# A change to a kernel

A Trainium2 kernel in Tile for eight cores. Each change is traced through the code before it is run; then its result is given, and at the end why.

## The inputs

From the reference program:

~~~python
D_MODEL = 2048
BATCH = 1
SEQ = 256
DEPTH = 2
CHUNK = 64
N_META = 16
N_A_LAYERS = DEPTH // 2
N_B_LAYERS = DEPTH - N_A_LAYERS
SSD_EXPAND = 2
SSD_D_INNER = SSD_EXPAND * D_MODEL
SSD_HEADDIM = 64
SSD_HEADS = SSD_D_INNER // SSD_HEADDIM
SSD_GROUPS = 8
SSD_HEADS_PER_GROUP = SSD_HEADS // SSD_GROUPS
SSD_STATE = 128
SSD_CONV = 4
SSD_CONV_DIM = SSD_D_INNER + 2 * SSD_GROUPS * SSD_STATE
SSD_IN_DIM = SSD_D_INNER + SSD_CONV_DIM + SSD_HEADS
SB_HEAD_DIM = 128
SB_HEADS = D_MODEL // SB_HEAD_DIM
SB_WIDTH = SB_HEADS * SB_HEAD_DIM
Q_BLOCK = 128
FFN_HIDDEN = -(-8 * D_MODEL // (3 * 256)) * 256
EPS = 1e-6
kernel_name = "yoco_ssd_stickbreaking_hybrid"
_drawn_inputs = setup_float32
def setup_float32(seed: int = 0) -> dict:
    key = jax.random.key(0)
    ks = jax.random.split(key, 24)
    f32 = jnp.float32
    def nrm(k, shape, scale):
        return jax.random.normal(k, shape, f32) * scale
    x = nrm(ks[0], (BATCH, SEQ, D_MODEL), 1.0)
    meta_tokens = nrm(ks[1], (N_META, D_MODEL), 1.0)
    norm_mix = 1.0 + nrm(ks[2], (DEPTH, D_MODEL), 0.02)
    norm_ffn = 1.0 + nrm(ks[3], (DEPTH, D_MODEL), 0.02)
    ssd_in_proj = nrm(ks[4], (N_A_LAYERS, D_MODEL, SSD_IN_DIM), D_MODEL ** -0.5)
    ssd_conv_w = nrm(ks[5], (N_A_LAYERS, SSD_CONV, SSD_CONV_DIM), SSD_CONV ** -0.5)
    ssd_conv_b = nrm(ks[6], (N_A_LAYERS, SSD_CONV_DIM), 0.02)
    dt0 = jnp.exp(jax.random.uniform(ks[7], (N_A_LAYERS, SSD_HEADS), f32,
                                     math.log(1e-3), math.log(1e-1)))
    ssd_dt_bias = dt0 + jnp.log(-jnp.expm1(-dt0))
    ssd_a_log = jnp.log(jax.random.uniform(ks[8], (N_A_LAYERS, SSD_HEADS), f32, 1.0, 16.0))
    ssd_d = 1.0 + nrm(ks[9], (N_A_LAYERS, SSD_HEADS), 0.02)
    ssd_norm = 1.0 + nrm(ks[10], (N_A_LAYERS, SSD_D_INNER), 0.02)
    ssd_out_proj = nrm(ks[11], (N_A_LAYERS, SSD_D_INNER, D_MODEL), SSD_D_INNER ** -0.5)
    kv_norm = 1.0 + nrm(ks[12], (D_MODEL,), 0.02)
    w_kv = nrm(ks[13], (D_MODEL, 2 * SB_WIDTH), D_MODEL ** -0.5)
    sb_w_q = nrm(ks[14], (N_B_LAYERS, D_MODEL, SB_WIDTH), D_MODEL ** -0.5)
    sb_w_o = nrm(ks[15], (N_B_LAYERS, SB_WIDTH, D_MODEL), SB_WIDTH ** -0.5)
    ffn_gate_up = nrm(ks[16], (DEPTH, D_MODEL, 2 * FFN_HIDDEN), D_MODEL ** -0.5)
    ffn_down = nrm(ks[17], (DEPTH, FFN_HIDDEN, D_MODEL), FFN_HIDDEN ** -0.5)
    final_norm = 1.0 + nrm(ks[18], (D_MODEL,), 0.02)
    return {"x": x, "meta_tokens": meta_tokens, "norm_mix": norm_mix, "norm_ffn": norm_ffn,
            "ssd_in_proj": ssd_in_proj, "ssd_conv_w": ssd_conv_w, "ssd_conv_b": ssd_conv_b,
            "ssd_dt_bias": ssd_dt_bias, "ssd_a_log": ssd_a_log, "ssd_d": ssd_d,
            "ssd_norm": ssd_norm, "ssd_out_proj": ssd_out_proj, "kv_norm": kv_norm,
            "w_kv": w_kv, "sb_w_q": sb_w_q, "sb_w_o": sb_w_o, "ffn_gate_up": ffn_gate_up,
            "ffn_down": ffn_down, "final_norm": final_norm}
def setup_float32(seed=0):
    import zlib
    import numpy as np
    out = dict(_drawn_inputs(seed))
    spreads = {}
    factors = {'norm_ffn': 3.654,
     'ssd_d': 4.469,
     'ssd_norm': 3.376,
     'kv_norm': 19.421,
     'final_norm': 8.083}
    for name, (base, spread) in spreads.items():
        noise = np.random.default_rng([zlib.crc32(name.encode()), seed]).standard_normal(out[name].shape)
        drawn = base * np.exp(spread * noise) if base else spread * noise
        out[name] = __import__('jax').numpy.asarray(drawn.astype(out[name].dtype))
    for name, factor in factors.items():
        out[name] = (out[name] * factor).astype(out[name].dtype)
    return out
def setup_inputs():
    return {k: jnp.asarray(v).astype(jnp.bfloat16) for k, v in setup_float32(0).items()}
~~~

## The kernel

This version passes the check below. Parts that the changes do not touch are left out, as marked.

~~~python
from contextlib import ExitStack
import ml_dtypes
import numpy as np
import concourse.bass as bass
from concourse import mybir
BF = mybir.dt.bfloat16
FH = mybir.dt.float16
F32 = mybir.dt.float32
AF = mybir.ActivationFunctionType
ALU = mybir.AluOpType
AX = ("core_a", "core_b", "hbm")
GROUPS = [list(range(8))]
EPS = 1e-6
L = 272
HALVES = ((0, 144), (144, 128))
CHUNKS = ((0, 16), (16, 128), (144, 128))
def input_shard_spec():
    return {
        "norm_ffn": (None, AX),
                "final_norm": (AX,),
        "ssd_norm": (None, AX),
        "ssd_d": (None, AX),
        "ssd_dt_bias": (None, AX),
        "ssd_a_log": (None, AX),
        "ssd_out_proj": (None, None, AX),
        "sb_w_q": (None, None, AX),
        "sb_w_o": (None, None, AX),
        "ffn_down": (None, None, AX),
    }
def const_table():
    i = np.arange(128)
    r, c = i[:, None], i[None, :]
    mats = [
        (r == c),
        (r <= c),
        (r > c),
        -(r >= c).astype(np.float32),
        (r < c),
        np.where(r >= c, -1e30, 0.0),
        np.full((128, 128), 1.0 / 2048.0),
        np.full((128, 128), -1.0),
        np.full((128, 128), 1.0),
    ]
    return np.concatenate([np.asarray(m, np.float32) for m in mats], axis=1).astype(
        ml_dtypes.bfloat16
    )
def kernel(tc, ins, outs):
    nc = tc.nc
    with ExitStack() as es:
        es.enter_context(tc.manual_schedule(engines={getattr(mybir.EngineType, e) for e in ("PE", "SP", "Activation", "DVE", "Pool")}))
        _body(tc, nc, ins, outs[0], es)
def _body(tc, nc, ins, out, es):
    V, S, P, T, SP = nc.vector, nc.scalar, nc.gpsimd, nc.tensor, nc.sync
    wp = es.enter_context(tc.sbuf_pool(name="wp", bufs=1))
    cp = es.enter_context(tc.sbuf_pool(name="cp", bufs=1))
    ap_ = es.enter_context(tc.sbuf_pool(name="act", bufs=1))
    pm = es.enter_context(tc.psum_pool(name="pm", bufs=4))
    pq = es.enter_context(tc.psum_pool(name="pq", bufs=4))
    early = ExitStack()
    tp = early.enter_context(tc.sbuf_pool(name="early", bufs=1))
    front = ExitStack()
    fp = front.enter_context(tc.sbuf_pool(name="front", bufs=1, side="right"))
    def acc():
        return pm.tile([128, 512], F32, name="ps_mm", tag="mm")
    def sm():
        return pq.tile([128, 512], F32, name="ps_sm", tag="sm")
    epst = cp.tile([128, 1], F32, name="epst")
    V.memset(epst[:], EPS)
    def ln_set():
        S.preload_act_table_set("natural_log_exp_and_others")
    def tanh_set():
        S.preload_act_table_set("exp_and_others")
    def rsqrt(dst, src, scale=1.0):
        S.activation(dst, src, AF.Ln, bias=epst[0 : dst.shape[0], :], scale=scale)
        S.activation(dst, dst, AF.Exp, scale=-0.5)
    def dep(later, earlier):
        tc.add_manual_dep(
            later.ins, earlier.ins.name,
            mybir.DependencyInfo(mybir.DependencyClass.Sync, mybir.DependencyReason.DATA),
            reason="weight pacing",
        )
    hist = []
    def wload(dst, src, pace=3):
        d = SP.dma_start(out=dst, in_=src)
        if pace and len(hist) >= pace:
            dep(d, hist[-pace])
        hist.append(d)
    blk = {}
    def open_block(outs, n):
        close_block()
        st = ExitStack()
        cc = st.enter_context(tc.collective(replica_groups=GROUPS, shared_outs=outs, sems=n))
        blk.update(st=st, cc=cc, k=0)
    def close_block():
        if blk.get("st"):
            blk["st"].close()
            blk["st"] = None
    def send(items):
        cc, k0 = blk["cc"], blk["k"]
        blk["k"] += len(items)
        incs = []
        for k, (d, s_, dims) in enumerate(items):
            f, r = dims.split(" ", 1)
            pat = f"R {dims} -> S {f} R {r}" if f != "1" else f"R p {r} -> S (R p) {r}"
            incs.append(cc.remote_dma_broadcast_einops(d, s_, remote_sem=cc.sems[k0 + k], repeat=pat))
        for k, (d, _, _) in enumerate(items):
            cc.wait_inc(cc.sems[k0 + k], incs[k], acquire=[d])
    xin = wp.tile([128, 3, 2048], BF, name="xin", tag="wgu1")
    xm, xt = xin[0:16, 2, :], xin[:, 0:2, :]
    SP.dma_start(out=xt[:, 0, :], in_=ins["x"][0, 0:128, :])
    SP.dma_start(out=xt[:, 1, :], in_=ins["x"][0, 128:256, :])
    SP.dma_start(out=xm, in_=ins["meta_tokens"][:, :])
    pid = SP.partition_id()
    gpid = P.partition_id()
    warm = fp.tile([128, 512], BF, name="warm", tag="pre")
    V.memset(warm[:], 0.0)
    pw = sm()
    for _ in range(14):
        T.matmul(pw[:], warm[:, 0:128], warm[:], start=True, stop=True)
    ln_set()
    ctab = nc.inline_tensor(const_table(), name="consts")
    ctv = ctab[:, :].rearrange("p (a f) -> p a f", f=128)
    cst = cp.tile([128, 9, 128], BF, name="cst")
    S.dma_start(out=cst[:, 0, :], in_=ctv[:, 0, :])
    IDN, TRI, U, NL, SU, NEG, MEAN, NONE, ONES = (cst[:, i, :] for i in range(9))
    stk = cp.tile([24, 128], BF, name="stk")
    stm = cp.tile([16, 128], BF, name="stm")
    stl = cp.tile([80, 128], BF, name="stl")
    def rows(ap):
        return ap.rearrange("(a p) -> a p", p=128)
    cw, cb = ins["ssd_conv_w"], ins["ssd_conv_b"]
    S.dma_start(out=stm[:], in_=rows(ins["norm_mix"][0, :]))
    for k in range(4):
        P.dma_start(out=stk[4 * k : 4 + 4 * k, :], in_=rows(cw[0, k, bass.ds(gpid * 512, 512)]))
    P.dma_start(out=stk[16:20, :], in_=cw[0, :, bass.ds(gpid * 128 + 4096, 128)])
    P.dma_start(out=stk[20:24, :], in_=cw[0, :, bass.ds(gpid * 128 + 5120, 128)])
    dtb = cp.tile([128, 8], BF, name="dtb")
    alog = cp.tile([128, 8], BF, name="alog")
    dsk = cp.tile([128, 4], BF, name="dsk")
    dv = ins["ssd_d"][0:1, :].rearrange("o (i h) -> o h i", h=2)
    with nc.allow_non_contiguous_dma(reason="8 head scalars"):
        P.dma_start(out=dsk[0:64, :], in_=dv[:, 0, :].to_broadcast([64, 4]))
        P.dma_start(out=dsk[64:128, :], in_=dv[:, 1, :].to_broadcast([64, 4]))
    cbr = cp.tile([1, 6, 128], BF, name="cbr")
    P.dma_start(
        out=cbr[:, 0:4, :], in_=cb[0:1, bass.ds(gpid * 512, 512)].rearrange("o (a p) -> o a p", p=128)
    )
    P.dma_start(out=cbr[:, 4, :], in_=cb[0:1, bass.ds(gpid * 128 + 4096, 128)])
    P.dma_start(out=cbr[:, 5, :], in_=cb[0:1, bass.ds(gpid * 128 + 5120, 128)])
    xo = fp.tile([128, 2, 256], BF, name="xo")
    xom = fp.tile([16, 256], BF, name="xom")
    P.dma_start(
        out=xo[:], in_=ins["x"][0, :, bass.ds(gpid * 256, 256)].rearrange("(t p) c -> p t c", p=128)
    )
    P.dma_start(out=xom[:], in_=ins["meta_tokens"][:, bass.ds(gpid * 256, 256)])
    gfin = cp.tile([128, 256], BF, name="gfin")
    P.dma_start(out=gfin[:], in_=ins["final_norm"][:].unsqueeze(0).to_broadcast([128, 256]))
    ip = ins["ssd_in_proj"][0].rearrange("(k p) c -> p k c", p=128)
    w_bc = wp.tile([128, 16, 264], BF, name="w_bc", tag="wbc")
    w_x = wp.tile([128, 16, 512], BF, name="w_x", tag="wx")
    w_z = wp.tile([128, 16, 512], BF, name="w_z", tag="wz")
    for q in range(4):
        ks = slice(4 * q, 4 * q + 4)
        wload(w_x[:, ks, :], ip[:, ks, bass.ds(pid * 512 + 4096, 512)], 0)
        if q == 1:
            SP.dma_start(out=w_bc[:, :, 256:264], in_=ip[:, :, bass.ds(pid * 8 + 10240, 8)])
            SP.dma_start(out=dtb[:], in_=ins["ssd_dt_bias"][0:1, :].to_broadcast([128, 8]))
            SP.dma_start(out=alog[:], in_=ins["ssd_a_log"][0:1, :].to_broadcast([128, 8]))
            SP.dma_start(out=cst[:, 1:9, :], in_=ctv[:, 1:9, :])
    for q in range(2):
        ks = slice(8 * q, 8 * q + 8)
        wload(w_bc[:, ks, 0:128], ip[:, ks, bass.ds(pid * 128 + 8192, 128)], 0)
    for q in range(2):
        ks = slice(8 * q, 8 * q + 8)
        wload(w_bc[:, ks, 128:256], ip[:, ks, bass.ds(pid * 128 + 9216, 128)], 0)
    for q in range(4):
        ks = slice(4 * q, 4 * q + 4)
        wload(w_z[:, ks, :], ip[:, ks, bass.ds(pid * 512, 512)], 0)
    SP.dma_start(out=stl[0:4, :], in_=ins["norm_ffn"][:, :].rearrange("l (a p) -> (l a) p", p=128))
    SP.dma_start(out=stl[4:8, :], in_=rows(ins["ssd_norm"][0, :]))
    SP.dma_start(out=stl[32:48, :], in_=rows(ins["kv_norm"][:]))
    SP.dma_start(out=stl[64:80, :], in_=rows(ins["norm_mix"][1, :]))
    w_out = wp.tile([128, 8, 4, 256], BF, name="w_out")
    wo_ = ins["ssd_out_proj"][0].rearrange("(r i p) c -> p r i c", i=4, p=128)
    for q in range(4):
        rs = slice(2 * q, 2 * q + 2)
        wload(w_out[:, rs], wo_[:, rs], 3)
    GC = ((0, 256), (256, 448))
    def load_gu(layer, gi):
        src = ins["ffn_gate_up"][layer].rearrange("(k p) c -> p k c", p=128)
        c0, cn = GC[gi]
        w = wp.tile([128, 16, 2, cn], BF, name=f"w_gu{layer}{gi}", tag=f"wgu{gi}")
        nq = 2 + 2 * gi
        for q in range(nq):
            ks = slice(16 // nq * q, 16 // nq * (q + 1))
            wload(w[:, ks, 0, :], src[:, ks, bass.ds(pid * 704 + c0, cn)])
            wload(w[:, ks, 1, :], src[:, ks, bass.ds(pid * 704 + 5632 + c0, cn)])
        return w
    def load_dn(layer, gate=None, gate3=None):
        w = dp.tile([128, 8, 6, 256], BF, name=f"w_dn{layer}", tag="wdn", bufs=1)
        src = ins["ffn_down"][layer].rearrange("(r f) c -> f r c", f=704)
        for i in range(5):
            wload(w[:, :, i, :], src[i * 128 : i * 128 + 128])
            if i == 0 and gate is not None:
                dep(hist[-1], gate)
            if i == 3 and gate3 is not None:
                dep(hist[-1], gate3)
        wload(w[0:64, :, 5, :], src[640:704])
        return w
    idf = cp.tile([128, 128], F32, name="idf")
    idh = cp.tile([128, 128], FH, name="idh")
    onef = cp.tile([8, 128], F32, name="onef")
    V.memset(onef[:], 1.0 / 2048.0)
    onr = cp.tile([1, 144], FH, name="onr")
    V.memset(onr[:], 1.0)
    gv = cp.tile([128, 80], F32, name="gv")
    gssd = cp.tile([128, 4], F32, name="gssd")
    dgd = tp.tile([128, 4, 128], BF, name="dgd")
    dskf = cp.tile([128, 4], F32, name="dskf")
    aneg = cp.tile([128, 8], F32, name="aneg")
    ss0 = cp.tile([128, 3, 2], F32, name="ss0")
    V.memset(ss0[:], 1.0)
    junk = fp.tile([128, 2048], BF, name="junk", tag="dgc")
    def square_v(dst, src, jk):
        V.scalar_tensor_tensor(jk, src, 1.0, src, op0=ALU.mult, op1=ALU.mult, accum_out=dst)
    def square_s(dst, src, jk):
        S.activation(jk, src, AF.Square, accum_out=dst)
    SQ = 1408
    r0 = cp.tile([128, 3], F32, name="r0")
    xn, xnm = xt.bitcast(FH), xm.bitcast(FH)
    def sq_row(dst, src, n):
        square_s(dst[:, 0:1], src[:, 0:SQ], junk[0:n, 0:SQ])
        square_v(dst[:, 1:2], src[:, SQ:], junk[0:n, SQ:])
    def norm_row(j, src, dst, n):
        sq_row(ss0[0:n, j, :], src, n)
        V.tensor_tensor(r0[0:n, j : j + 1], ss0[0:n, j, 0:1], ss0[0:n, j, 1:2], op=ALU.add)
        rsqrt(r0[0:n, j : j + 1], r0[0:n, j : j + 1], 1.0 / 2048.0)
        V.tensor_scalar(dst, src, r0[0:n, j : j + 1], None, op0=ALU.mult)
    uT = [fp.tile([128, 16, n], FH, name=f"uT{h}") for h, (t0, n) in enumerate(HALVES)]
    gc = cp.tile([128, 40], F32, name="gc")
    def transpose_in(src, m, dst):
        per = min(8, 1024 // m)
        for b in range(16 // per):
            pt = pq.tile([128, 1024], FH, name="pt", tag="sm")
            for k in range(per):
                kt = b * per + k
                T.transpose(pt[:, k * m : k * m + m], src[:, kt * 128 : kt * 128 + 128], idh[0:m, 0:m])
            if b == 0:
                V.tensor_tensor(
                    dst[:, b * per : b * per + per, :], pt[:, 0 : per * m].rearrange("p (k t) -> p k t", t=m),
                    gc[:, b * per : b * per + per].unsqueeze(2).to_broadcast([128, per, m]), op=ALU.mult,
                )
            else:
                for k in range(per):
                    kt = b * per + k
                    S.activation(dst[:, kt, :], pt[:, k * m : k * m + m], AF.Copy, scale=gc[:, kt : kt + 1])
    norm_row(1, xt[:, 0, :], xn[:, 0, :], 128)
    V.tensor_copy(idh[:], IDN)
    pst = pq.tile([128, 1024], BF, name="pst", tag="sm")
    T.transpose(pst[:, 0:16], stm[:], IDN[0:16, 0:16])
    V.tensor_copy(gc[:, 0:16], pst[:, 0:16])
    norm_row(2, xt[:, 1, :], xn[:, 1, :], 128)
    transpose_in(xn[:, 0, :], 128, uT[0][:, :, 16:144])
    norm_row(0, xm, xnm, 16)
    transpose_in(xn[:, 1, :], 128, uT[1][:])
    transpose_in(xnm, 16, uT[0][:, :, 0:16])
    w_gu0 = [load_gu(0, 0), load_gu(0, 1)]
    pre = fp.tile([128, 6, L + 3], FH, name="pre", tag="pre")
    V.memset(pre[:, :, 0:3], 0.0)
    dt8 = cp.tile([128, 3, 8], F32, name="dt8")
    dA = cp.tile([128, 3, 8], FH, name="dA")
    dtv = cp.tile([128, 3, 8], F32, name="dtv")
    dab = cp.tile([128, 3, 8], F32, name="dab")
    S.activation(aneg[:], alog[:], AF.Exp)
    V.tensor_scalar(aneg[:], aneg[:], -1.0, None, op0=ALU.mult)
    pd = sm()
    for j, (h, t0) in enumerate(((0, 0), (0, 16), (1, 0))):
        for kt in range(16):
            T.matmul(
                pd[:, 8 * j : 8 * j + 8], uT[h][:, kt, t0 : t0 + 128], w_bc[:, kt, 256:264],
                start=(kt == 0), stop=(kt == 15),
            )
    def b3(ap):
        return ap.unsqueeze(1).to_broadcast([128, 3, 8])
    V.tensor_tensor(dtv[:], pd[:, 0:24].rearrange("p (j h) -> p j h", h=8), b3(dtb[:]), op=ALU.add)
    S.activation(dab[:], dtv[:], AF.Abs)
    S.activation(dab[:], dab[:], AF.Exp, scale=-1.0)
    S.activation(dab[:], dab[:], AF.Ln, bias=1.0)
    V.scalar_tensor_tensor(dtv[:], dtv[:], 0.0, dab[:], op0=ALU.max, op1=ALU.add)
    V.tensor_scalar(dt8[:], dtv[:], 0.125, None, op0=ALU.mult)
    V.tensor_tensor(dA[:], dtv[:], b3(aneg[:]), op=ALU.mult)
    dgc = fp.tile([128, 4, 6, 128], BF, name="dgc", tag="dgc")
    pst = pq.tile([128, 1024], BF, name="pst3", tag="sm")
    T.transpose(pst[:, 0:24], stk[:], IDN[0:24, 0:24])
    V.tensor_copy(gc[:, 16:40], pst[:, 0:24])
    for i in (0, 1, 2, 3, 4, 5):
        for k in range(4):
            o = 16 + 4 * k + i if i < 4 else 32 + 4 * (i - 4) + k
            V.tensor_scalar(dgc[:, k, i, :], IDN, gc[:, o : o + 1], None, op0=ALU.mult)
    def bc_heads(ap, n, w):
        return ap.unsqueeze(2).to_broadcast([n, 8, w])
    dax, vv, dec, e1, e2 = {}, {}, {}, {}, {}
    el = None
    def prep(j):
        t0, n = CHUNKS[j]
        dax[j] = fp.tile([128, 8, 64], FH, name=f"dax{j}", tag="dax", bufs=2)
        V.tensor_copy(dax[j][0:n], bc_heads(dA[0:n, j, :], n, 64))
        vv[j] = fp.tile([128, 8, n], FH, name=f"vv{j}", tag="vv" if j else "vv0", bufs=1)
        P.tensor_tensor(
            vv[j][0:n], bc_heads(dA[0:n, j, :], n, n),
            TRI[0:n, 0:n].unsqueeze(1).to_broadcast([n, 8, n]), op=ALU.mult,
        )
    prep(0)
    prep(1)
    def decays(j):
        t0, n = CHUNKS[j]
        daxf = dax[j][:].rearrange("p h d -> p (h d)")
        if j > 0:
            pe = sm()
            for i in range(4):
                T.matmul(
                    pe[:, i * n : i * n + n], daxf[0:n, i * 128 : i * 128 + 128], TRI[0:n, 0:n],
                    start=True, stop=True,
                )
            e1[j] = tp.tile([128, 4, n], FH, name=f"e1{j}")
            S.activation(e1[j][:], pe[:, 0 : 4 * n].rearrange("p (i q) -> p i q", q=n), AF.Exp)
        if j < 2:
            p2 = sm()
            T.matmul(p2[0:n, 0:8], U[0:n, 0:n], dA[0:n, j, :], start=True, stop=True)
            e2[j] = tp.tile([128, 8], F32, name=f"e2{j}")
            S.activation(e2[j][0:n, :], p2[0:n, 0:8], AF.Exp)
        dec[j] = tp.tile([128, 8, n], FH, name=f"dec{j}")
        for hh in range(2):
            pseg = sm()
            hs = slice(4 * hh, 4 * hh + 4)
            pv = pseg[0:n, 0 : 4 * n].rearrange("p (h q) -> p h q", q=n)
            T.matmul(pv, U[0:n, 0:n], vv[j][0:n, hs, :], start=True, stop=True)
            S.activation(dec[j][0:n, hs, :], pv, AF.Exp)
        if j == 1:
            nonlocal el
            pl = sm()
            T.matmul(pl[:, 0:512], ONES[0:n, :], daxf[0:n, :], start=True, stop=True)
            el = tp.tile([128, 512], FH, name="el")
            S.activation(el[:], pl[:, 0:512], AF.Exp)
    act = [tp.tile([128, 6, n], FH, name=f"act{h}") for h, (t0, n) in enumerate(HALVES)]
    zg = [tp.tile([128, 4, n], FH, name=f"zg{h}") for h, (t0, n) in enumerate(HALVES)]
    def in_tile(i, h):
        t0, n = HALVES[h]
        ps = acc()
        for kt in range(16):
            w = (
                w_x[:, kt, i * 128 : i * 128 + 128]
                if i < 4
                else w_bc[:, kt, (i - 4) * 128 : (i - 4) * 128 + 128]
            )
            T.matmul(ps[:, 0:n], w, uT[h][:, kt, :], start=(kt == 0), stop=(kt == 15))
        if i % 2:
            S.copy(pre[:, i, 3 + t0 : 3 + t0 + n], ps[:, 0:n])
        else:
            V.tensor_copy(pre[:, i, 3 + t0 : 3 + t0 + n], ps[:, 0:n])
    def silu2(dst, src, n):
        th = fp.tile([128, 144], F32, name="th", bufs=2)
        S.activation(th[:, 0:n], src, AF.Tanh, scale=0.5)
        V.scalar_tensor_tensor(dst, th[:, 0:n], 1.0, src, op0=ALU.add, op1=ALU.mult)
    def conv(i, h):
        t0, n = HALVES[h]
        pc = sm()
        T.matmul(pc[:, 0:n], cbr[:, i, :], onr[:, 0:n], start=True, stop=False)
        for k in range(4):
            T.matmul(
                pc[:, 0:n], dgc[:, k, i, :], pre[:, i, t0 + k : t0 + k + n], start=False, stop=(k == 3)
            )
        silu2(act[h][:, i, :], pc[:, 0:n], n)
    def z_tile(i, h):
        z_act(i, h, z_mm(i, h))
    def z_act(i, h, ps):
        n = HALVES[h][1]
        silu2(zg[h][:, i, :], ps[:, 0:n], n)
    def z_mm(i, h):
        t0, n = HALVES[h]
        ps = acc()
        for kt in range(16):
            T.matmul(
                ps[:, 0:n], w_z[:, kt, i * 128 : i * 128 + 128], uT[h][:, kt, :],
                start=(kt == 0), stop=(kt == 15),
            )
        return ps
    mine_g = [ap_.tile([128, 4, n], FH, name=f"mg{h}", tag=f"mg{h}") for h, (t0, n) in enumerate(HALVES)]
    recv_g = [ap_.tile([128, 8, 4, n], FH, name=f"rg{h}", tag=f"rg{h}") for h, (t0, n) in enumerate(HALVES)]
    xd, bt, Sst, gt = {}, {}, {}, {}
    for h in range(2):
        gt[h] = tp.tile([128, 4, HALVES[h][1]], F32, name=f"gt{h}")
    def ssd_in(j):
        t0, n = CHUNKS[j]
        h = 0 if j < 2 else 1
        sl = slice(t0 - HALVES[h][0], t0 - HALVES[h][0] + n)
        px = pq.tile([128, 1024], FH, name="px", tag="sm")
        for i in range(4):
            T.transpose(px[0:n, i * 128 : i * 128 + 128], act[h][:, i, sl], idh[:])
        if j < 2:
            T.transpose(px[0:n, 512:640], act[h][:, 4, sl], idh[:])
        pcb = sm()
        T.matmul(pcb[0:n, 0:n], act[h][:, 4, sl], act[h][:, 5, sl], start=True, stop=True)
        cbm = tp.tile([128, 128], FH, name="cbm", bufs=1)
        V.tensor_tensor(cbm[0:n, 0:n], pcb[0:n, 0:n], TRI[0:n, 0:n], op=ALU.mult)
        xd[j] = tp.tile([128, 8, 64], FH, name=f"xd{j}", tag=f"xd{j % 2}")
        V.tensor_tensor(
            xd[j][0:n], px[0:n, 0:512].rearrange("p (h d) -> p h d", d=64),
            bc_heads(dt8[0:n, j, :], n, 64), op=ALU.mult,
        )
        V.tensor_tensor(
            dec[j][0:n], dec[j][0:n],
            cbm[0:n, 0:n].unsqueeze(1).to_broadcast([n, 8, n]), op=ALU.mult,
        )
        if j < 2:
            bt[j] = tp.tile([128, 128], FH, name=f"bt{j}")
            S.copy(bt[j][0:n, :], px[0:n, 512:640])
    def ssd_y(j):
        t0, n = CHUNKS[j]
        h = 0 if j < 2 else 1
        sl = slice(t0 - HALVES[h][0], t0 - HALVES[h][0] + n)
        py = acc()
        for i in range(4):
            T.matmul(
                py[:, i * n : i * n + n], dgd[:, i, :], act[h][:, i, sl],
                start=(i == 0), stop=False, skip_group_check=True,
            )
        if j > 0:
            pof = sm()
            for i in range(4):
                T.matmul(
                    pof[:, i * n : i * n + n], Sst[j - 1][:, i * 128 : i * 128 + 128], act[h][:, 5, sl],
                    start=True, stop=True,
                )
        for hd in range(8):
            po = (hd % 2) * 64
            T.matmul(
                py[po : po + 64, (hd // 2) * n : (hd // 2) * n + n], xd[j][0:n, hd, :], dec[j][0:n, hd, :],
                start=False, stop=True, skip_group_check=True,
            )
        pyv = py[:, 0 : 4 * n].rearrange("p (i q) -> p i q", q=n)
        g_ = gt[h][:, :, sl]
        if j > 0:
            V.tensor_tensor(g_, e1[j][:], pof[:, 0 : 4 * n].rearrange("p (i q) -> p i q", q=n), op=ALU.mult)
            V.tensor_tensor(g_, g_, pyv, op=ALU.add)
            return lambda: V.tensor_tensor(g_, g_, zg[h][:, :, sl], op=ALU.mult)
        return lambda: V.tensor_tensor(g_, pyv, zg[h][:, :, sl], op=ALU.mult)
    def ssd_state(j):
        t0, n = CHUNKS[j]
        xe = tp.tile([128, 8, 64], FH, name="xe", tag="xe", bufs=1)
        P.tensor_tensor(xe[0:n], xd[j][0:n], bc_heads(e2[j][0:n, :], n, 64), op=ALU.mult)
        ps = sm()
        T.matmul(ps[:, 0:512], bt[j][0:n, :], xe[0:n].rearrange("p h d -> p (h d)"), start=True, stop=True)
        Sst[j] = tp.tile([128, 512], FH, name=f"Sst{j}")
        if j == 0:
            V.tensor_copy(Sst[j][:], ps[:, 0:512])
        else:
            P.tensor_tensor(el[:], el[:], Sst[0][:], op=ALU.mult)
            V.tensor_tensor(Sst[j][:], el[:], ps[:, 0:512], op=ALU.add)
    sqg = {}
    def gate_sq(h):
        ln_set()
        sqg[h] = tp.tile([128, 4, 144], BF, name="sq", tag="sq", bufs=1)
        S.activation(sqg[h][:, :, 0 : HALVES[h][1]], gt[h][:], AF.Square)
    def gate_send(h):
        n = HALVES[h][1]
        pn = sm()
        for i in range(4):
            T.matmul(pn[:, 0:n], MEAN, sqg[h][:, i, 0:n], start=(i == 0), stop=(i == 3))
        rg = tp.tile([128, 144], F32, name="rgn", bufs=1)
        rsqrt(rg[:, 0:n], pn[:, 0:n])
        tanh_set()
        for i in range(4):
            V.scalar_tensor_tensor(
                mine_g[h][:, i, :], gt[h][:, i, :], gssd[:, i : i + 1], rg[:, 0:n],
                op0=ALU.mult, op1=ALU.mult,
            )
        send([(recv_g[h][:], mine_g[h][:], "p i c")])
    def stream_tiles(name, ns, sstag):
        rh = [ap_.tile([128, 8, 2, n], BF, name=f"{name}{h}", tag=f"h0{h}") for h, n in enumerate(ns)]
        rs = [ap_.tile([8, n], F32, name=f"{name}ss{h}", tag=f"ss{sstag}{h}") for h, n in enumerate(ns)]
        return rh, rs
    rh1, rs1 = stream_tiles("h1", (144, 128), 1)
    open_block([t[:] for t in recv_g + rh1 + rs1], 6)
    in_tile(0, 0)
    in_tile(1, 0)
    in_tile(2, 0)
    decays(0)
    in_tile(3, 0)
    decays(1)
    prep(2)
    in_tile(0, 1)
    decays(2)
    tanh_set()
    pst = pq.tile([128, 1024], BF, name="pst2", tag="sm")
    for b in range(3):
        m = (8, 16, 16)[b]
        T.transpose(pst[:, 32 * b : 32 * b + m], stl[32 * b : 32 * b + m, :], IDN[32 * b : 32 * b + m, 32 * b : 32 * b + m])
        V.tensor_copy(gv[:, 32 * b : 32 * b + m], pst[:, 32 * b : 32 * b + m])
    V.tensor_scalar(gssd[:], gv[:, 4:8], 0.5, None, op0=ALU.mult)
    V.tensor_copy(idf[:], IDN)
    V.tensor_scalar(dskf[:], dsk[:], 0.5, None, op0=ALU.mult)
    for i in range(4):
        V.tensor_scalar(dgd[:, i, :], IDN, dskf[:, i : i + 1], None, op0=ALU.mult)
    hres = cp.tile([128, 2, L], F32, name="hres", tag="he")
    for a in range(2):
        pt = pq.tile([128, 1024], BF, name="pt", tag="sm")
        cs = slice(a * 128, a * 128 + 128)
        T.transpose(pt[:, 0:16], xom[:, cs], IDN[0:16, 0:16])
        T.transpose(pt[:, 16:144], xo[:, 0, cs], IDN)
        T.transpose(pt[:, 144:272], xo[:, 1, cs], IDN)
        V.tensor_copy(hres[:, a, :], pt[:, 0:L])
    in_tile(4, 0)
    conv(0, 0)
    in_tile(5, 0)
    for i in (1, 2, 3, 4):
        conv(i, 0)
    conv(5, 0)
    in_tile(1, 1)
    ssd_in(0)
    ssd_in(1)
    in_tile(2, 1)
    in_tile(3, 1)
    ssd_state(0)
    for i in range(4):
        z_tile(i, 0)
    ssd_y(0)()
    ssd_y(1)()
    in_tile(4, 1)
    conv(0, 1)
    in_tile(5, 1)
    gate_sq(0)
    ssd_state(1)
    gate_send(0)
    for i in (1, 2, 3, 4, 5):
        conv(i, 1)
    z_tile(0, 1)
    z_tile(1, 1)
    ssd_in(2)
    z_tile(2, 1)
    ps = z_mm(3, 1)
    g1 = ssd_y(2)
# ... lines 543 to 545 left out
    front.close()
    dp = es.enter_context(tc.sbuf_pool(name="dn", bufs=1, side="right", reuse_waits="tile"))
    def finish_half(ps2, hf, hin, hout, n, g, rh, rs, scale):
        sq = ap_.tile([128, 2, 144], BF, name="sqh", tag="sqh")
        mh = ap_.tile([128, 2, n], BF, name="mh", tag=f"mh{hf}")
        for a in range(2):
            V.scalar_tensor_tensor(hout[:, a, :], ps2[a], scale, hin[:, a, :], op0=ALU.mult, op1=ALU.add)
            if g is None:
                V.tensor_copy(mh[:, a, :], hout[:, a, :])
            else:
                V.tensor_scalar(mh[:, a, :], hout[:, a, :], gv[:, g + a : g + a + 1], None, op0=ALU.mult)
        send([(rh[hf][:], mh[:], "p a c")])
        P.tensor_tensor(sq[:, :, 0:n], hout, hout, op=ALU.mult)
        def tail():
            pn = sm()
            for a in range(2):
                T.matmul(pn[0:1, 0:n], ONES[:, 0:1], sq[:, a, 0:n], start=(a == 0), stop=(a == 1))
            ms = ap_.tile([1, n], F32, name="ms", tag=f"ms{hf}")
            V.tensor_copy(ms[:], pn[0:1, 0:n])
            send([(rs[hf][:], ms[:], "1 c")])
        return tail
    def row_scale(rs, n, tanh=True):
        pn = sm()
        T.matmul(pn[:, 0:n], onef[:], rs[:], start=True, stop=True)
        R = lt.tile([128, n], F32, name="R", tag="R")
        ln_set()
        rsqrt(R[:], pn[:, 0:n])
        if tanh:
            tanh_set()
        return R
    w_kv = wp.tile([128, 16, 2, 256], BF, name="w_kv", tag="wx")
    wk = ins["w_kv"].rearrange("(k p) c -> p k c", p=128)
    for q in range(2):
        ks = slice(8 * q, 8 * q + 8)
        for s_ in range(2):
            wload(w_kv[:, ks, s_, :], wk[:, ks, bass.ds(pid * 256 + s_ * 2048, 256)])
    class Ffn:
        def __init__(self, layer, w, rh, rs, ns):
            self.layer, self.w, self.rh, self.rs, self.ns = layer, w, rh, rs, ns
            self.wm = wp.tile([128, 16, 2, 64], BF, name=f"w_mix{layer}", tag="wbc")
            self.r3 = [ap_.tile([128, 8, 3, n], FH, name=f"r3{layer}{h}", tag=f"rg{h}") for h, n in enumerate(ns)]
            self.r2 = [ap_.tile([128, 8, 2, n], FH, name=f"r2{layer}{h}", tag=f"r2{h}") for h, n in enumerate(ns)]
            self.r1 = [ap_.tile([64, 8, n], FH, name=f"r1{layer}{h}", tag=f"r1{h}") for h, n in enumerate(ns)]
            self.m3 = [lt.tile([128, 3, n], FH, name="m3", tag=f"m3{h}", bufs=1) for h, n in enumerate(ns)]
            self.m2 = [lt.tile([128, 2, n], FH, name="m2", tag=f"m2{h}", bufs=1) for h, n in enumerate(ns)]
            self.m1 = [lt.tile([64, n], FH, name="m1", tag=f"m1{h}", bufs=1) for h, n in enumerate(ns)]
        def mix(self):
            for s_ in range(2):
                V.tensor_copy(self.wm[:, :, s_, :], self.w[1][:, :, s_, 384:448])
        def unit(self, hf, i):
            n = self.ns[hf]
            ps = acc()
            if i == 5:
# ... lines 599 to 603 left out
                R = self.R
                g_, u_, m, R1, R2 = ps[0:64, 0:n], ps[64:128, 0:n], 64, R[0:64, :], R[64:128, :]
                dst = self.m1[hf][:]
            else:
# ... lines 608 to 616 left out
                R = self.R
                g_, u_, m, R1, R2 = ps[:, 0:n], ps[:, n : 2 * n], 128, R[:], R[:]
                dst = self.m3[hf][:, i, :] if i < 3 else self.m2[hf][:, i - 3, :]
            gr = lt.tile([128, 144], F32, name="gr")
            ur = lt.tile([128, 144], F32, name="ur")
            th = lt.tile([128, 144], F32, name="thf")
# ... lines 623 to 627 left out
        def send3(self, hf):
            send([(self.r3[hf][:], self.m3[hf][:], "p i c")])
        def send2(self, hf):
            send([(self.r1[hf][:], self.m1[hf][:], "p c"), (self.r2[hf][:], self.m2[hf][:], "p i c")])
        def kpairs(self, hf):
            for r in range(8):
                for i in range(3):
                    yield r, i, 128, self.r3[hf][:, r, i, :]
            for r in range(8):
                yield r, 5, 64, self.r1[hf][:, r, :]
            for r in range(8):
                for i in range(2):
                    yield r, 3 + i, 128, self.r2[hf][:, r, i, :]
    h1 = cp.tile([128, 2, L], F32, name="h1", tag="ho")
    def out_proj(hf, between=None):
        t0, n = HALVES[hf]
        p2 = []
# ... lines 645 to 658 left out
    early.close()
    lt = es.enter_context(tc.sbuf_pool(name="late", bufs=2, reuse_waits="tile"))
    tail = out_proj(1)
    f0 = Ffn(0, w_gu0, rh1, rs1, (144, 128))
# ... lines 663 to 670 left out
    w_qo = wp.tile([128, 2, 16, 256], BF, name="w_qo", tag="wz")
# ... lines 672 to 682 left out
    h2 = cp.tile([128, 2, L], F32, name="h2", tag="he")
    rh2, rs2 = stream_tiles("h2", (144, 128), 2)
    def down0(hf):
        t0, n = HALVES[hf]
        ps = acc()
# ... lines 688 to 698 left out
    mine_o = [ap_.tile([128, 2, 128], FH, name=f"mo{h}", tag=f"mg{h}") for h in range(2)]
    recv_o = [ap_.tile([128, 8, 2, 128], FH, name=f"ro{h}", tag=f"rg{h}") for h in range(2)]
    def scale_kv(k0, k1):
        for kt in range(k0, k1):
            V.tensor_scalar(w_kv[:, kt].bitcast(FH), w_kv[:, kt], gv[:, 32 + kt : 33 + kt], None, op0=ALU.mult)
    def scale_q(k0, k1):
        for kt in range(k0, k1):
            S.activation(w_qo[:, 0, kt].bitcast(FH), w_qo[:, 0, kt], AF.Copy, scale=gv[:, 64 + kt : 65 + kt])
# ... lines 707 to 726 left out
    kT = lt.tile([128, 2, L], FH, name="kT", bufs=1)
    vT = lt.tile([128, 2, L], FH, name="vT", bufs=1)
    qT = lt.tile([128, 2, 256], FH, name="qT", bufs=1)
    vt = lt.tile([128, 3, 256], FH, name="vt", bufs=1)
    Rk = {}
    def kq(hf):
        t0, n = HALVES[hf]
        sl = slice(t0, t0 + n)
        q0 = 16 if hf == 0 else 0
        for hd in range(2):
# ... lines 737 to 743 left out
            if hd == 0:
                R = Rk[hf] = row_scale(rs2[hf], n, False)
# ... lines 746 to 758 left out
    def vproj(hf):
        t0, n = HALVES[hf]
        R = Rk[hf]
# ... lines 762 to 771 left out
    def v_tok(hf):
        for j in ((0, 1), (2,))[hf]:
            t0, n = CHUNKS[j]
            pv = pq.tile([128, 1024], FH, name="pv", tag="sm")
            for hd in range(2):
                T.transpose(pv[0:n, hd * 128 : hd * 128 + 128], vT[:, hd, t0 : t0 + n], idh[:])
            V.tensor_copy(vt[0:n, j, :], pv[0:n, 0:256])
    sp, att = {}, {}
    def att_z(hf):
# ... lines 781 to 783 left out
        tiles = list(range(hf + 2))
        for j in tiles:
# ... lines 786 to 792 left out
            ab[j] = lt.tile([128, 256], F32, name="aab", tag=f"aab{j}", bufs=1)
# ... lines 794 to 796 left out
            s_ = lt.tile([128, 2, 128], FH, name="spt", tag=f"sp{j}{hf}", bufs=1)
# ... lines 798 to 806 left out
    def att_e(hf):
        qs = slice(hf * 128, hf * 128 + 128)
        tiles = list(range(hf + 2))
        for j in reversed(tiles):
# ... lines 811 to 822 left out
            a_ = lt.tile([128, 2, 128], FH, name="att", tag=f"att{j}", bufs=1)
            S.activation(a_[0:n].rearrange("p h q -> p (h q)"), pE[0:n, 0:256], AF.Exp)
            att[j] = a_
    def att_o(hf):
        tiles = list(range(hf + 2))
        po = acc()
        for hd in range(2):
            for j in reversed(tiles):
                n = CHUNKS[j][1]
                T.matmul(
                    po[:, hd * 128 : hd * 128 + 128], vt[0:n, j, hd * 128 : hd * 128 + 128],
                    att[j][0:n, hd, :], start=(j == tiles[-1]), stop=(j == 0),
                )
        V.tensor_copy(mine_o[hf][:].rearrange("p h q -> p (h q)"), po[:, 0:256])
        send([(recv_o[hf][:], mine_o[hf][:], "p h c")])
    h3 = cp.tile([128, 2, 256], F32, name="h3", tag="ho")
# ... lines 839 to 884 left out
    recv_f = [ap_.tile([128, 8, 129], F32, name=f"rf{h}", tag=f"h0{h}") for h in range(2)]
    open_block([f1.r3[1][:], recv_f[0][:], f1.r1[1][:], f1.r2[1][:]], 4)
    h3t = cp.tile([128, 2, 256], F32, name="h3t", tag="he")
    for t in range(2):
        pt = sm()
# ... lines 890 to 892 left out
    def down1(hf):
        ps = acc()
        ks = list(f1.kpairs(hf))
        for kk, (r, i, m, src) in enumerate(ks):
            T.matmul(ps[:, 0:256], src, w_dn1[0:m, r, i, :], start=(kk == 0), stop=(kk == len(ks) - 1))
        h4 = lt.tile([128, 256], F32, name="h4", bufs=1)
        V.scalar_tensor_tensor(h4[:], ps[:, 0:256], 0.5, h3t[:, hf, :], op0=ALU.mult, op1=ALU.add)
        mf = ap_.tile([128, 129], F32, name=f"mf{hf}", tag=f"mh{hf}")
        jk = lt.tile([128, 256], BF, name="jk", bufs=1)
        S.activation(jk[:], h4[:], AF.Square, accum_out=mf[:, 128:129])
        V.tensor_tensor(mf[:, 0:128].bitcast(BF), h4[:], gfin[:], op=ALU.mult)
        send([(recv_f[hf][:], mf[:], "p c")])
    def final(hf):
        st = lt.tile([128, 1], F32, name="st")
# ... lines 907 to 911 left out
        fo = ap_.tile([128, 8, 256], BF, name="fo", tag=f"rg{hf}")
# ... lines 913 to 935 left out
~~~

## The check

Each version is built for the chip and then run in the instruction-level simulator with its race detector on. The run must end, and the outputs must be finite and agree with the reference within bounds. A version can fail by a data race, a semaphore race, a deadlock, NaN or inf, wrong values, a read of memory that it has not written, or a refusal by the build. The simulator fills memory that was never written with NaN and refuses most reads of bytes that still belong to an earlier tile. Tile gives a tile its slot at its first write; tiles of one tag take their slots in the order in which the code first writes them, while other ready work may be reordered; a deadlock over slots is found when the kernel is built.

## Change 1, to the kernel above

~~~diff
--- before.py
+++ after.py
@@ -40,6 +40,7 @@
         np.full((128, 128), 1.0 / 2048.0),
         np.full((128, 128), -1.0),
         np.full((128, 128), 1.0),
+        (r // 8 == c // 8),
     ]
     return np.concatenate([np.asarray(m, np.float32) for m in mats], axis=1).astype(
         ml_dtypes.bfloat16
@@ -106,24 +107,26 @@
         for k, (d, _, _) in enumerate(items):
             cc.wait_inc(cc.sems[k0 + k], incs[k], acquire=[d])
     xin = wp.tile([128, 3, 2048], BF, name="xin", tag="wgu1")
-    xm, xt = xin[0:16, 2, :], xin[:, 0:2, :]
+    xm, xt = xin[:, 2, 0:256], xin[:, 0:2, :]
     SP.dma_start(out=xt[:, 0, :], in_=ins["x"][0, 0:128, :])
     SP.dma_start(out=xt[:, 1, :], in_=ins["x"][0, 128:256, :])
-    SP.dma_start(out=xm, in_=ins["meta_tokens"][:, :])
+    SP.dma_start(out=xm, in_=ins["meta_tokens"][:, :].rearrange("t (q c) -> (t q) c", q=8))
     pid = SP.partition_id()
     gpid = P.partition_id()
     warm = fp.tile([128, 512], BF, name="warm", tag="pre")
     V.memset(warm[:], 0.0)
-    pw = sm()
-    for _ in range(14):
-        T.matmul(pw[:], warm[:, 0:128], warm[:], start=True, stop=True)
+    pw = pm.tile([128, 512], F32, name="ps_w", tag="mm")
+    def warmup(k):
+        for _ in range(k):
+            T.matmul(pw[:], warm[:, 0:128], warm[:], start=True, stop=True)
+    warmup(13)
     ln_set()
     ctab = nc.inline_tensor(const_table(), name="consts")
     ctv = ctab[:, :].rearrange("p (a f) -> p a f", f=128)
-    cst = cp.tile([128, 9, 128], BF, name="cst")
-    S.dma_start(out=cst[:, 0, :], in_=ctv[:, 0, :])
-    IDN, TRI, U, NL, SU, NEG, MEAN, NONE, ONES = (cst[:, i, :] for i in range(9))
-    stk = cp.tile([24, 128], BF, name="stk")
+    cst = cp.tile([128, 10, 128], BF, name="cst")
+    S.dma_start(out=cst[:, 0:10:9, :], in_=ctv[:, 0:10:9, :])
+    IDN, TRI, U, NL, SU, NEG, MEAN, NONE, ONES, BLK = (cst[:, i, :] for i in range(10))
+    stk = cp.tile([30, 128], BF, name="stk")
     stm = cp.tile([16, 128], BF, name="stm")
     stl = cp.tile([80, 128], BF, name="stl")
     def rows(ap):
@@ -134,6 +137,9 @@
         P.dma_start(out=stk[4 * k : 4 + 4 * k, :], in_=rows(cw[0, k, bass.ds(gpid * 512, 512)]))
     P.dma_start(out=stk[16:20, :], in_=cw[0, :, bass.ds(gpid * 128 + 4096, 128)])
     P.dma_start(out=stk[20:24, :], in_=cw[0, :, bass.ds(gpid * 128 + 5120, 128)])
+    P.dma_start(out=stk[24:28, :], in_=rows(cb[0, bass.ds(gpid * 512, 512)]))
+    P.dma_start(out=stk[28:29, :], in_=cb[0:1, bass.ds(gpid * 128 + 4096, 128)])
+    P.dma_start(out=stk[29:30, :], in_=cb[0:1, bass.ds(gpid * 128 + 5120, 128)])
     dtb = cp.tile([128, 8], BF, name="dtb")
     alog = cp.tile([128, 8], BF, name="alog")
     dsk = cp.tile([128, 4], BF, name="dsk")
@@ -141,12 +147,6 @@
     with nc.allow_non_contiguous_dma(reason="8 head scalars"):
         P.dma_start(out=dsk[0:64, :], in_=dv[:, 0, :].to_broadcast([64, 4]))
         P.dma_start(out=dsk[64:128, :], in_=dv[:, 1, :].to_broadcast([64, 4]))
-    cbr = cp.tile([1, 6, 128], BF, name="cbr")
-    P.dma_start(
-        out=cbr[:, 0:4, :], in_=cb[0:1, bass.ds(gpid * 512, 512)].rearrange("o (a p) -> o a p", p=128)
-    )
-    P.dma_start(out=cbr[:, 4, :], in_=cb[0:1, bass.ds(gpid * 128 + 4096, 128)])
-    P.dma_start(out=cbr[:, 5, :], in_=cb[0:1, bass.ds(gpid * 128 + 5120, 128)])
     xo = fp.tile([128, 2, 256], BF, name="xo")
     xom = fp.tile([16, 256], BF, name="xom")
     P.dma_start(
@@ -211,8 +211,6 @@
     idh = cp.tile([128, 128], FH, name="idh")
     onef = cp.tile([8, 128], F32, name="onef")
     V.memset(onef[:], 1.0 / 2048.0)
-    onr = cp.tile([1, 144], FH, name="onr")
-    V.memset(onr[:], 1.0)
     gv = cp.tile([128, 80], F32, name="gv")
     gssd = cp.tile([128, 4], F32, name="gssd")
     dgd = tp.tile([128, 4, 128], BF, name="dgd")
@@ -220,7 +218,7 @@
     aneg = cp.tile([128, 8], F32, name="aneg")
     ss0 = cp.tile([128, 3, 2], F32, name="ss0")
     V.memset(ss0[:], 1.0)
-    junk = fp.tile([128, 2048], BF, name="junk", tag="dgc")
+    junk = fp.tile([128, 2048], BF, name="junk")
     def square_v(dst, src, jk):
         V.scalar_tensor_tensor(jk, src, 1.0, src, op0=ALU.mult, op1=ALU.mult, accum_out=dst)
     def square_s(dst, src, jk):
@@ -237,7 +235,7 @@
         rsqrt(r0[0:n, j : j + 1], r0[0:n, j : j + 1], 1.0 / 2048.0)
         V.tensor_scalar(dst, src, r0[0:n, j : j + 1], None, op0=ALU.mult)
     uT = [fp.tile([128, 16, n], FH, name=f"uT{h}") for h, (t0, n) in enumerate(HALVES)]
-    gc = cp.tile([128, 40], F32, name="gc")
+    gc = cp.tile([128, 46], F32, name="gc")
     def transpose_in(src, m, dst):
         per = min(8, 1024 // m)
         for b in range(16 // per):
@@ -261,9 +259,28 @@
     V.tensor_copy(gc[:, 0:16], pst[:, 0:16])
     norm_row(2, xt[:, 1, :], xn[:, 1, :], 128)
     transpose_in(xn[:, 0, :], 128, uT[0][:, :, 16:144])
-    norm_row(0, xm, xnm, 16)
+    warmup(3)
+    ssm = cp.tile([128, 1], F32, name="ssm")
+    square_s(ssm[:], xm, junk[:, 0:256])
+    V.tensor_copy(idf[:], IDN)
+    blkf = fp.tile([128, 128], F32, name="blkf")
+    V.tensor_copy(blkf[:], BLK)
+    pb = sm()
+    T.matmul(pb[:, 0:1], blkf[:], ssm[:], start=True, stop=True)
+    rm = cp.tile([128, 1], F32, name="rm")
+    rsqrt(rm[:], pb[:, 0:1], 1.0 / 2048.0)
+    V.tensor_scalar(xnm, xm, rm[:], None, op0=ALU.mult)
+    warmup(4)
     transpose_in(xn[:, 1, :], 128, uT[1][:])
-    transpose_in(xnm, 16, uT[0][:, :, 0:16])
+    pt = pq.tile([128, 1024], FH, name="pt", tag="sm")
+    for a in range(2):
+        T.transpose(pt[:, a * 128 : a * 128 + 128], xnm[:, a * 128 : a * 128 + 128], idh[:])
+    for a in range(2):
+        V.tensor_tensor(
+            uT[0][:, a:16:2, 0:16], pt[:, a * 128 : a * 128 + 128].rearrange("p (t q) -> p q t", q=8),
+            gc[:, a:16:2].unsqueeze(2).to_broadcast([128, 8, 16]), op=ALU.mult,
+        )
+    warmup(3)
     w_gu0 = [load_gu(0, 0), load_gu(0, 1)]
     pre = fp.tile([128, 6, L + 3], FH, name="pre", tag="pre")
     V.memset(pre[:, :, 0:3], 0.0)
@@ -289,14 +306,9 @@
     V.scalar_tensor_tensor(dtv[:], dtv[:], 0.0, dab[:], op0=ALU.max, op1=ALU.add)
     V.tensor_scalar(dt8[:], dtv[:], 0.125, None, op0=ALU.mult)
     V.tensor_tensor(dA[:], dtv[:], b3(aneg[:]), op=ALU.mult)
-    dgc = fp.tile([128, 4, 6, 128], BF, name="dgc", tag="dgc")
     pst = pq.tile([128, 1024], BF, name="pst3", tag="sm")
-    T.transpose(pst[:, 0:24], stk[:], IDN[0:24, 0:24])
-    V.tensor_copy(gc[:, 16:40], pst[:, 0:24])
-    for i in (0, 1, 2, 3, 4, 5):
-        for k in range(4):
-            o = 16 + 4 * k + i if i < 4 else 32 + 4 * (i - 4) + k
-            V.tensor_scalar(dgc[:, k, i, :], IDN, gc[:, o : o + 1], None, op0=ALU.mult)
+    T.transpose(pst[:, 0:30], stk[:], IDN[0:30, 0:30])
+    V.tensor_copy(gc[:, 16:46], pst[:, 0:30])
     def bc_heads(ap, n, w):
         return ap.unsqueeze(2).to_broadcast([n, 8, w])
     dax, vv, dec, e1, e2 = {}, {}, {}, {}, {}
@@ -344,6 +356,10 @@
             S.activation(el[:], pl[:, 0:512], AF.Exp)
     act = [tp.tile([128, 6, n], FH, name=f"act{h}") for h, (t0, n) in enumerate(HALVES)]
     zg = [tp.tile([128, 4, n], FH, name=f"zg{h}") for h, (t0, n) in enumerate(HALVES)]
+    cv = {}
+    def tap(i, k):
+        o = 16 + 4 * k + i if i < 4 else 32 + 4 * (i - 4) + k
+        return gc[:, o : o + 1]
     def in_tile(i, h):
         t0, n = HALVES[h]
         ps = acc()
@@ -354,23 +370,23 @@
                 else w_bc[:, kt, (i - 4) * 128 : (i - 4) * 128 + 128]
             )
             T.matmul(ps[:, 0:n], w, uT[h][:, kt, :], start=(kt == 0), stop=(kt == 15))
-        if i % 2:
-            S.copy(pre[:, i, 3 + t0 : 3 + t0 + n], ps[:, 0:n])
-        else:
-            V.tensor_copy(pre[:, i, 3 + t0 : 3 + t0 + n], ps[:, 0:n])
+        S.copy(pre[:, i, 3 + t0 : 3 + t0 + n], ps[:, 0:n])
+        cv[i, h] = fp.tile([128, 144], F32, name="cv", bufs=6)
+        S.activation(
+            cv[i, h][:, 0:n], ps[:, 0:n], AF.Identity, scale=tap(i, 3), bias=gc[:, 40 + i : 41 + i]
+        )
     def silu2(dst, src, n):
         th = fp.tile([128, 144], F32, name="th", bufs=2)
         S.activation(th[:, 0:n], src, AF.Tanh, scale=0.5)
         V.scalar_tensor_tensor(dst, th[:, 0:n], 1.0, src, op0=ALU.add, op1=ALU.mult)
     def conv(i, h):
         t0, n = HALVES[h]
-        pc = sm()
-        T.matmul(pc[:, 0:n], cbr[:, i, :], onr[:, 0:n], start=True, stop=False)
-        for k in range(4):
-            T.matmul(
-                pc[:, 0:n], dgc[:, k, i, :], pre[:, i, t0 + k : t0 + k + n], start=False, stop=(k == 3)
+        c = cv[i, h][:, 0:n]
+        for k in range(3):
+            V.scalar_tensor_tensor(
+                c, pre[:, i, t0 + k : t0 + k + n], tap(i, k), c, op0=ALU.mult, op1=ALU.add
             )
-        silu2(act[h][:, i, :], pc[:, 0:n], n)
+        silu2(act[h][:, i, :], c, n)
     def z_tile(i, h):
         z_act(i, h, z_mm(i, h))
     def z_act(i, h, ps):
@@ -489,16 +505,20 @@
     in_tile(3, 0)
     decays(1)
     prep(2)
-    in_tile(0, 1)
+    in_tile(4, 0)
     decays(2)
     tanh_set()
+    conv(0, 0)
+    conv(1, 0)
+    in_tile(5, 0)
+    conv(2, 0)
+    conv(3, 0)
     pst = pq.tile([128, 1024], BF, name="pst2", tag="sm")
     for b in range(3):
         m = (8, 16, 16)[b]
         T.transpose(pst[:, 32 * b : 32 * b + m], stl[32 * b : 32 * b + m, :], IDN[32 * b : 32 * b + m, 32 * b : 32 * b + m])
         V.tensor_copy(gv[:, 32 * b : 32 * b + m], pst[:, 32 * b : 32 * b + m])
     V.tensor_scalar(gssd[:], gv[:, 4:8], 0.5, None, op0=ALU.mult)
-    V.tensor_copy(idf[:], IDN)
     V.tensor_scalar(dskf[:], dsk[:], 0.5, None, op0=ALU.mult)
     for i in range(4):
         V.tensor_scalar(dgd[:, i, :], IDN, dskf[:, i : i + 1], None, op0=ALU.mult)
@@ -510,30 +530,32 @@
         T.transpose(pt[:, 16:144], xo[:, 0, cs], IDN)
         T.transpose(pt[:, 144:272], xo[:, 1, cs], IDN)
         V.tensor_copy(hres[:, a, :], pt[:, 0:L])
-    in_tile(4, 0)
-    conv(0, 0)
-    in_tile(5, 0)
-    for i in (1, 2, 3, 4):
-        conv(i, 0)
+    z_tile(0, 0)
+    conv(4, 0)
+    z_tile(1, 0)
     conv(5, 0)
-    in_tile(1, 1)
+    z_tile(2, 0)
+    z_tile(3, 0)
     ssd_in(0)
     ssd_in(1)
-    in_tile(2, 1)
-    in_tile(3, 1)
+    in_tile(4, 1)
+    in_tile(5, 1)
+    conv(4, 1)
     ssd_state(0)
-    for i in range(4):
-        z_tile(i, 0)
+    in_tile(0, 1)
+    conv(5, 1)
     ssd_y(0)()
     ssd_y(1)()
-    in_tile(4, 1)
+    in_tile(1, 1)
     conv(0, 1)
-    in_tile(5, 1)
     gate_sq(0)
     ssd_state(1)
+    in_tile(2, 1)
     gate_send(0)
-    for i in (1, 2, 3, 4, 5):
-        conv(i, 1)
+    conv(1, 1)
+    in_tile(3, 1)
+    conv(2, 1)
+    conv(3, 1)
     z_tile(0, 1)
     z_tile(1, 1)
     ssd_in(2)
~~~

### Trace

1. The diff, in order.
- `const_table`: a tenth matrix, `r // 8 == c // 8`.
- `xm` becomes `xin[:, 2, 0:256]`, with the meta tokens rearranged to 128 partitions.
- `pw` moves from tag "sm" to "mm"; `warmup(k)` reuses it.
- `cst` has 10 planes; ACT loads planes 0 and 9. `stk` grows to 30 rows, and `cb` goes there; `cbr` and `onr` go.
- `junk` loses tag "dgc", and `gc` grows to 46 columns.
- Meta norm: `ssm`, `blkf`, `pb`, `rm`, two transposes, two strided writes to `uT[0]`; the `idf` copy moves up.
- `dgc` is removed. `in_tile` writes `pre` and a new `cv` (6 slots), and `conv` becomes three VectorE operations.
- The order of `in_tile`, `conv` and `z_tile` changes.

2. Meta layout. "t (q c) -> (t q) c" puts token t, columns 256q to 256q+255, on partition 8t+q: 16·8 = 128 partitions of 256 values, filling `xm` exactly. `square_s(ssm[:], xm, junk[:, 0:256])` gives one partial sum per partition. `blkf` is 1 where r//8 equals c//8, so `pb[8t+q]` sums the eight parts of token t. The scale 1/2048 and `epst[0:128]` match a row of 2048. The block matrix is symmetric, so the transposed stationary operand changes nothing.

3. Is `xnm` written over `xm` too early? The in-place multiply takes `rm`, which follows `pb`, which follows `ssm`, the earlier read. Both types are 2 bytes and each element keeps its address.

4. The transposes. Part a of `xnm` gives `pt[p, 128a + 8t + q]`, which is column 256q + 128a + p, hence kt = 2q+a. The destination `uT[0][:, a:16:2, 0:16]` runs over q, then t; the source "p (t q) -> p q t" does likewise. At a=1, q=7, kt is 15, and `gc[:, 1:16:2]` ends at column 15. Shapes are [128, 8, 16] throughout. Only one tensor input is in PSUM, as the Trainium skill's page "PSUM — Partial Sum Buffer" requires for VectorE, and a strided 2-byte read there is element aligned.

5. Constants. `0:10:9` selects 0 and 9, and SP writes 1:9, so all ten planes have a writer. `BLK` and `IDN` are read only after the ACT DMA that Tile tracks. `idf` is copied after `IDN` arrives, and its later readers still see one writer.

6. Does `pw` starve or collide? Tag "mm" has four slots. `pw` holds one until `warmup(3)`, which precedes every `acc()` call. It is never read, and all its writers are on TensorE. `warm` shares tag "pre" with `pre`, whose first write, `V.memset(pre[:, :, 0:3], 0.0)`, comes after the last warmup in the code, so the slot wait points backwards only.

7. `stk` and `gc`. Rows 0–15 are taps 4k+i, 16–19 and 20–23 the B and C taps, 24–27 the x biases, 28 and 29 the B and C biases. Thirty rows are transposed and copied to `gc[:, 16:46]`. `tap(0, 0)` is 16, `tap(3, 3)` is 31, `tap(5, 3)` is 39; bias 40+i ends at 45. The copy precedes the first `in_tile`. All rows are written, so no NaN enters the transpose.

8. Convolution arithmetic. `pre` index 3+t holds token t, so output t takes taps from indices t to t+3. Tap 3 is token t itself, applied with the bias from PSUM by the Identity activation; k = 0, 1, 2 come from `pre`. For half 0 the reads end at 145, for half 1 they begin at 144, whose first three indices were written by `in_tile(i, 0)`. Columns 0:3 are zeroed. `c` is fp32, updated in place at the same positions; the scalars are [128,1] fp32 and all inputs start in quadrant 0.

9. Can the `cv` ring block? First writes run (0,0) to (5,0), filling slots 0–5. Then (4,1) takes slot 0 after `conv(0, 0)`, (5,1) slot 1 after `conv(1, 0)`, (0,1) slot 2 after `conv(2, 0)`, (1,1) slot 3 after `conv(3, 0)`, (2,1) slot 4 after `conv(4, 0)`, and (3,1) slot 5 after `conv(5, 0)`. Each releasing convolution stands earlier in the code, so no cycle forms.

10. Activation tables. Could Identity or Tanh meet the wrong set? Every Tanh follows `tanh_set()`; `conv(0, 1)` precedes `gate_sq(0)`, and `conv(1, 1)` follows `gate_send(0)`, which ends with `tanh_set()`. `in_tile(2, 1)` falls between with only copy and Identity. The Trainium skill's page "ScalarE: Activation LUTs" says cheap functions such as copy and identity are in every set.

11. Reordered consumers. `ssd_in(0)` needs six half-0 convolutions; all precede it. `ssd_y(0)` needs `zg[0]` and `dgd`, both earlier. `ssd_in(2)` follows convolutions 4, 5, 0, 1, 2, 3 of half 1. `xd[2]` reuses xd0 after `ssd_y(0)` and `ssd_state(0)`. Both `prep(2)` slots are freed by `decays(0)` and `decays(1)`.

12. Space, bytes per partition. wp: 28672 + 16384·4 + 8448 = 102656. cp: about 10464. act: 46308 from the printed tags. early: 25920. front: pre 3300, xo and xom 1536, junk 4096, uT 8704, blkf 512, dax 2048, vv 2304, th 1152, cv 3456, together 27108. Sum 212456; rounding tiles to 32 bytes adds about 280, giving 212736. The limit of 224 KiB less 16 KiB of scratch is about 212,800, so fewer than 100 remain. The net growth is about 450 bytes: `dgc` (6144), `cbr` (1536) and `onr` (288) pay for most of the additions. The sum fits narrowly; an unprinted tag would tighten it, but the printed lines show none. `load_dn` and "late" come after front and early close; `w_dn` at 24576 is below the space that front leaves.

13. PSUM accesses. `ps` is read by ACT twice, in queue order after the last matmul; no other engine reads it. `conv` no longer takes PSUM slots, so "sm" pressure falls. `w_gu01` shares "wgu1" with `xin`, and its load is placed after the `xnm` transposes, so SP waits on earlier readers only.

14. Weighing. No fault was established. The riskiest new access is the reused `cv` slot at `in_tile(4, 1)`, closed by `conv(0, 0)` ahead of it; the meta layout closes through `a:16:2`. The remaining doubt is the narrow SBUF margin. The forecast is that the version passes.

Verdict before the run: it passes the check (chance of passing: 85 in 100).

### Result

The version passed the check.

## Why change 1 passed

A near version deadlocked:

~~~text
concourse.bass_interp.DeadlockException: Deadlock detected!
Tile blkf_263 (needed by I-264, InstTensorCopy from kernel.py::267) is waiting for a slot of tag 'xo' of pool 'front' (bufs=1); all of that tag's slots are held by xo_164.
Tile w_gu01_315 (needed by I-316, InstDMACopy from kernel.py::85) is waiting for a slot of tag 'wgu1' of pool 'wp' (bufs=1); all of that tag's slots are held by xin_119.
If the tiles on a line above must be live at the same time, raise bufs= for their tag or give some of them another tag.
Core 0, ins I-266, InstMatmult from kernel.py::269 deadlocked waiting for instruction I-264, InstTensorCopy from kernel.py::267 to complete in instruction I-266
[cut]
~~~

From that version to this one:

~~~diff
--- before.py
+++ after.py
@@ -264,5 +264,5 @@
     square_s(ssm[:], xm, junk[:, 0:256])
     V.tensor_copy(idf[:], IDN)
-    blkf = fp.tile([128, 128], F32, name="blkf", tag="xo")
+    blkf = fp.tile([128, 128], F32, name="blkf")
     V.tensor_copy(blkf[:], BLK)
     pb = sm()
@@ -372,5 +372,5 @@
             T.matmul(ps[:, 0:n], w, uT[h][:, kt, :], start=(kt == 0), stop=(kt == 15))
         S.copy(pre[:, i, 3 + t0 : 3 + t0 + n], ps[:, 0:n])
-        cv[i, h] = fp.tile([128, 144], F32, name="cv", bufs=3)
+        cv[i, h] = fp.tile([128, 144], F32, name="cv", bufs=6)
         S.activation(
             cv[i, h][:, 0:n], ps[:, 0:n], AF.Identity, scale=tap(i, 3), bias=gc[:, 40 + i : 41 + i]
~~~

The delicate place is the new VectorE copy `V.tensor_copy(blkf[:], BLK)`. Its fp32 block matrix feeds `T.matmul(pb[:, 0:1], blkf[:], ssm[:], ...)`. Here `blkf` has its own default tag, so its first write waits for no slot.

In the near version it carried `tag="xo"`, and the message says that single slot was held by `xo_164`. The last readers of `xo` are the `hres` transposes, such as `T.transpose(pt[:, 16:144], xo[:, 0, cs], IDN)`. They come later in TensorE's order than the `pb` matmul, which the message shows (I-266) waiting for the copy I-264. The copy waits for the transposes and they wait behind the matmul, so the cycle closes.

The second line of the message, `w_gu01_315` waiting for `xin_119`, is likely a consequence: `xnm` lies in `xin` and its last readers wait on `rm`, hence on `pb`.

The rule, from the message and the task statement, is that a tile takes its slot at its first write and waits while all of its tag's slots are held.

The other changed line, `bufs=6`, also matters. With 3, `cv[3, 0]` would wait for `conv(0, 0)`, whose Tanh stands behind it on ScalarE: likely a second deadlock, not run alone.

On a chip. No chip run of this version is shown, and a pass in the simulator leaves that open.

The trace in hindsight. The forecast was right. Step 9 carries the most weight: it walks all twelve `cv` first writes through six slots and finds each releasing `conv` earlier in the code, which holds on recount.

One detail of step 11 is false: `decays(0)` reads nothing from `dax[0]`, since every use of `daxf` stands under `if j > 0:` or `if j == 1:`, so that `dax` slot needs only the end of its write in `prep(0)`. The `vv` slot is freed by `decays(1)` as stated, and the step's conclusion holds.

The fault that the near version's message names was not examined. Step 12 counts `blkf` as 512 bytes of its own in `front`, but no step asks whose slot its first write takes. The pass settles the margin left open in steps 12 and 14: the recount gives 212456, 212736 after rounding, just under the limit of about 212,800. Step 12 allowed for an unprinted tag; the build accepted the total.

To carry over. When a change adds a tile on an existing one-slot tag, check that the last reader of the tile holding it comes before, in engine order, whatever waits for the new tile's first write.
